# A change to a kernel

A Trainium2 kernel in Tile for eight cores. Each change is traced through the code before it is run; then its result is given, and at the end why.

## The inputs

From the reference program:

~~~python
D_MODEL = 1024
BATCH = 1
SEQ = 256
DEPTH = 1
DEC_BATCH = 1
DEC_SEQ = 2048
PAST_LEN = 128
D_MIX = D_MODEL
N_MIXERS = 4
D_BRANCH = D_MIX // N_MIXERS
N_GROUPS = 4
D_GROUP = D_BRANCH // N_GROUPS
POOL_WINDOWS = (2, 4, 8, 16)
CHUNK = 128
GRID_W = 64
NA_KH_MAX = 8
NA_KW = 16
N_IN_SLICES = 11
D_IN = N_IN_SLICES * D_BRANCH
RMS_EPS = 1e-6
LN_EPS = 1e-5
kernel_name = "hybrid_parallel_group_encoder"
_first_inputs = setup_float32
_narrow_inputs = setup_float32
_drawn_inputs = setup_float32
def setup_float32(seed: int = 0) -> dict:
    key = jax.random.key(0)
    ks = jax.random.split(key, 17)
    f32 = jnp.float32
    n = lambda k, s: jax.random.normal(k, s, f32)
    return {
        "x_prompt": n(ks[0], (BATCH, SEQ, D_MODEL)),
        "x_sample": n(ks[1], (DEC_BATCH, DEC_SEQ, D_MODEL)),
        "c_prompt": n(ks[2], (BATCH, D_MODEL)),
        "c_sample": n(ks[3], (DEC_BATCH, D_MODEL)),
        "norm_g": 1.0 + 0.02 * n(ks[4], (DEPTH, D_MODEL)),
        "w_ada": n(ks[5], (DEPTH, D_MODEL, 3 * D_MODEL)) * (0.5 * D_MODEL ** -0.5),
        "b_ada": 0.02 * n(ks[6], (DEPTH, 3 * D_MODEL)),
        "w_in": n(ks[7], (DEPTH, D_MODEL, D_IN)) * D_MODEL ** -0.5,
        "w_out": n(ks[8], (DEPTH, D_MIX, D_MODEL)) * D_MIX ** -0.5,
        "pool_w": n(ks[9], (DEPTH, N_GROUPS, D_GROUP, D_GROUP)) * D_GROUP ** -0.5,
        "pool_scale": 1.0 + 0.02 * n(ks[10], (DEPTH, D_BRANCH)),
        "sgu_norm_g": 1.0 + 0.02 * n(ks[11], (DEPTH, D_BRANCH)),
        "sgu_w": n(ks[12], (DEPTH, N_GROUPS, CHUNK, CHUNK)) * CHUNK ** -0.5,
        "sgu_b": 1.0 + 0.02 * n(ks[13], (DEPTH, N_GROUPS, CHUNK)),
        "fnet_w": n(ks[14], (DEPTH, N_GROUPS, D_GROUP, D_GROUP)) * D_GROUP ** -0.5,
        "na_rpb": 0.1 * n(ks[15], (DEPTH, N_GROUPS, 2 * NA_KH_MAX - 1, 2 * NA_KW - 1)),
        "final_norm_g": 1.0 + 0.02 * n(ks[16], (D_MODEL,)),
    }
def setup_float32(seed=0):
    import zlib
    import numpy as np
    out = dict(_first_inputs(seed))
    spreads = {}
    factors = {'norm_g': 8.0,
     'b_ada': 4.513,
     'pool_scale': 8.0,
     'sgu_norm_g': 8.0,
     'sgu_b': 8.0,
     'na_rpb': 8.0,
     'final_norm_g': 2.864}
    for name, (base, spread) in spreads.items():
        noise = np.random.default_rng([zlib.crc32(name.encode()), seed]).standard_normal(out[name].shape)
        drawn = base * np.exp(spread * noise) if base else spread * noise
        out[name] = __import__('jax').numpy.asarray(drawn.astype(out[name].dtype))
    for name, factor in factors.items():
        out[name] = (out[name] * factor).astype(out[name].dtype)
    return out
def setup_float32(seed=0):
    out = dict(_narrow_inputs(seed))
    wider = {'pool_scale': 4.62,
     'sgu_norm_g': 6.08,
     'sgu_b': 6.27,
     'na_rpb': 7.51,
     'final_norm_g': 3.37}
    for name, times in wider.items():
        mean = out[name].mean()
        out[name] = (mean + times * (out[name] - mean)).astype(out[name].dtype)
    return out
def setup_float32(seed=0):
    import zlib
    import numpy as np
    out = dict(_drawn_inputs(seed))
    spreads = {}
    factors = {}
    for name, (base, spread) in spreads.items():
        noise = np.random.default_rng([zlib.crc32(name.encode()), seed]).standard_normal(out[name].shape)
        drawn = base * np.exp(spread * noise) if base else spread * noise
        out[name] = __import__('jax').numpy.asarray(drawn.astype(out[name].dtype))
    for name, factor in factors.items():
        out[name] = (out[name] * factor).astype(out[name].dtype)
    return out
def setup_inputs():
    return {k: jnp.asarray(v).astype(jnp.bfloat16) for k, v in setup_float32(0).items()}
~~~

## The kernel

This version passes the check below. Parts that the changes do not touch are left out, as marked.

~~~python
import numpy as np
import ml_dtypes
from concourse import mybir
import concourse.bass as bass
from concourse.libnrt import PhysicalAddress, get_dma_mask_from_physical, logical_to_physical_core_id
BF = mybir.dt.bfloat16
F32 = mybir.dt.float32
AF = mybir.ActivationFunctionType
ALU = mybir.AluOpType
AX = ("core_a", "core_b", "hbm")
G8 = [list(range(8))]
NEG = -1.0e30
# ... lines 13 to 15 left out
    return np.ascontiguousarray(np.asarray(a, dtype=np.float64).astype(np.float32)).astype(ml_dtypes.bfloat16)
def _tables():
# ... lines 18 to 20 left out
    lt = np.arange(8)[None, :, None]
    l = lt * 128 + p
    par, m = np.meshgrid(np.arange(2), np.arange(128), indexing="ij")
    ct = np.zeros((8, 128, 8, 2, 256))
# ... lines 25 to 50 left out
    for i in range(8):
        for g, w in enumerate((2, 4, 8, 16)):
            for L, n, o in ((2048, 256, 0), (256, 32, 256)):
                tt = n * i + np.arange(n)
                lo = np.clip(tt - w // 2, 0, L)
                hi = np.clip(tt - w // 2 + w, 0, L)
                ic[i, 64 * (g % 2):64 * (g % 2) + 64, g // 2, o:o + n] = 1.0 / (hi - lo)
    cm = np.zeros((128, 2, 40))
    for half in range(2):
        cc = 32 * half + 31 - np.arange(32)
# ... lines 61 to 64 left out
        cm[:, half] = np.tile(mm[:, (0 if half == 0 else 24):(40 if half == 0 else 64)], (4, 1))
# ... lines 66 to 73 left out
def kernel(tc, ins, outs):
    nc = tc.nc
    T = {k: nc.inline_tensor(v, name="tab_" + k) for k, v in _tables().items()}
    pid = nc.partition_id()
    POOLE = [mybir.EngineType.Pool]
    def popc(m):
        return bin(m).count("1")
    def phys(arm, rank):
# ... lines 82 to 91 stand in the diff
                   for s in range(8) for e in plan(s) if e[0] == r)
    import contextlib
    es = contextlib.ExitStack()
    with es:
        es.enter_context(tc.manual_schedule())
        sb = es.enter_context(tc.sbuf_pool(name="sb", bufs=1))
        wk = es.enter_context(tc.sbuf_pool(name="wk", bufs=2))
        ps = es.enter_context(tc.psum_pool(name="ps", bufs=8))
        def S(name, shape, dt=BF):
            return sb.tile(shape, dt, name=name)
        def P(shape, dt=F32, name="pb"):
            return ps.tile(shape, dt, name=name, tag="bank")
        xe = S("xe", [128, 2, 8, 256])
        wada = xe[:].rearrange("p a b c -> p (a b c)")[:, 0:3072].rearrange("p (k c) -> p k c", k=8)
        cvec = S("cvec", [128, 2, 8])
# ... lines 107 to 119 stand in the diff
        nc.gpsimd.dma_start(out=xt[48:56, 2, :], in_=ins["x_sample"][0, bass.ds((pid * 256 + 2040) % 2048, 8), :])
# ... lines 121 to 143 stand in the diff
        cmask = blob[:, 36:116].rearrange("p (h c) -> p h c", h=2)
        cs64 = blob[:, 116:372].rearrange("p (f c) -> p f c", f=2)
        icnt = blob[:, 372:948].rearrange("p (a c) -> p a c", a=2)
        dftp = blob[:, 948:1076].rearrange("p (l f c) -> p l f c", l=2, f=2)
# ... lines 148 to 150 left out
        for h in range(4):
            src = scr[0:1, 0:1]
            src = bass.AP(tensor=src.tensor, offset=src.offset + 64 - 24 + 465 * h, ap=[[1, 32], [31, 15], [1, 48]])
            nc.sync.dma_start(out=rtab[32 * h:32 * h + 32], in_=src)
        mhalf = S("mhalf", [128, 1], F32)
# ... lines 156 to 171 stand in the diff
        csil = S("csil", [128, 2, 8])
        nc.vector.scalar_tensor_tensor(out=csil[:], in0=cth[:], scalar=1.0, in1=cvec[:], op0=ALU.add, op1=ALU.mult)
        nc.vector.tensor_scalar(out=csil[:], in0=csil[:], scalar1=0.5, scalar2=None, op0=ALU.mult)
        mps = P([128, 3, 2])
        for t in range(3):
            for k in range(8):
# ... lines 178 to 219 stand in the diff
        nc.vector.scalar_tensor_tensor(out=amul[:], in0=modv[:, 8:16, :], scalar=1.0,
                                       in1=cols[:, 0:8].rearrange("p (k o) -> p k o", o=1).broadcast_to([128, 8, 2]),
# ... lines 222 to 234 stand in the diff
        bias = S("bias", [128, 4, 2, 8, 40])
        for a in range(4):
            nc.gpsimd.tensor_copy(out=bias[:, a], in_=btab[:, :, 3:11, :])
        nc.gpsimd.tensor_copy(out=pbias[:, :, bass.ds((pid % 2) * 24, 40)], in_=btab[:, bass.ds(pid % 2, 1), bass.ds(7 - pid // 2, 4), :].rearrange("p o r c -> p (o r) c"))
        def proj_ch(s, ct, n=288):
            p_ = P([128, 512])
            for k in range(8):
                nc.tensor.matmul(p_[:, 0:n], win[s][:, k, ct * 128:(ct + 1) * 128], hT[:, k, 0:n], start=(k == 0), stop=(k == 7))
            return p_
        def proj_tok(s, t):
            p_ = P([128, 512])
            for k in range(8):
                nc.tensor.matmul(p_[:, 0:256], hT[:, k, t * 128:t * 128 + 128], win[s][:, k, :], start=(k == 0), stop=(k == 7))
            return p_
        prm = P([128, 3, 2, 32])
        def proj_prm(i, s):
# ... lines 251 to 351 stand in the diff
                if hi <= lo:
                    continue
                v = bias[:, a, :, lo:hi, :]
# ... lines 355 to 363 stand in the diff
                nc.tensor.matmul(gps[:, k * 128:(k + 1) * 128], gb[:, 4 * hf + k, 0:1].broadcast_to([128, 128]), ident[:], start=True, stop=True)
            nc.scalar.copy(out=gB[:, hf * 512:(hf + 1) * 512], in_=gps[:])
        for ct in range(2):
            p_ = proj_ch(D_Q, ct)
            for hh in range(2):
                sl = slice(64 * hh, 64 * hh + 64)
                src = p_[sl, 0:288].rearrange("p (t q) -> p t q", q=32)[:, :, ::-1]
                if hh:
# ... lines 372 to 387 stand in the diff
            p_ = proj_ch(A_IN, ct, 320)
            nc.scalar.copy(out=abuf[:, ct, 8:264], in_=p_[:, 0:256])
            nc.scalar.copy(out=abufp[:, ct, 8:40], in_=p_[:, 256:288])
            nc.vector.tensor_tensor(out=abufp[:, ct, 0:8], in0=p_[:, 288:296], in1=hmask[:, 0:8], op=ALU.mult)
# ... lines 392 to 397 stand in the diff
            W = n + 16
            s2 = wk.tile([128, 2, 272], BF, name="s2")
            s4 = wk.tile([128, 2, 272], BF, name="s4")
            s8 = wk.tile([128, 272], BF, name="s8")
# ... lines 402 to 412 left out
        yT = S("yT", [128, 8, 288])
# ... lines 414 to 418 left out
        def f_gate(s, nm, ct):
            p_ = proj_ch(s, ct)
            def fin_():
                th = wk.tile([128, 288], BF, name="th")
                nc.scalar.activation(out=th[:], in_=p_[:, 0:288], func=AF.Tanh, scale=0.5)
                nc.vector.scalar_tensor_tensor(out=sg[nm][:, ct, :], in0=th[:], scalar=1.0, in1=p_[:, 0:288], op0=ALU.add, op1=ALU.mult)
                if nm == "b" and ct == 1:
                    nc.vector.tensor_tensor(out=u[:], in0=u[:], in1=sg["b"][:], op=ALU.mult)
# ... lines 427 to 434 stand in the diff
            if tiles[j] is None:
# ... lines 436 to 449 stand in the diff
            sc = wk.tile([128, 320], F32, name="sc")
            nm_ = wk.tile([128, 1], F32, name="nm_")
            fl = lambda ap: ap.rearrange("p r c -> p (r c)")
# ... lines 453 to 457 left out
            nc.vector.tensor_scalar(out=dg[:], in0=ident[:], scalar1=sm[:], scalar2=None, op0=ALU.mult)
            st_[j] = dg
        def att_tr(j):
# ... lines 461 to 470 stand in the diff
            pts = wk.tile([128, 4, 128], BF, name="pts")
            (nc.scalar.copy if j % 2 else nc.vector.tensor_copy)(out=pts[:, 0:nb], in_=pt[:, 0:nb])
            st_[j] = pts
        def att_pv(j):
            pts = st_[j]
            if tiles[j] is None:
# ... lines 477 to 483 stand in the diff
                return
            a, half = tiles[j]
            if half == 0:
                opst[a] = P([128, 2, 2, 64])
            ops = opst[a]
            vv = vE if a % 2 == 0 else vO
            for ct in range(2):
                for b in range(4):
                    nc.tensor.matmul(ops[:, ct, half, :], vv[:, a // 2 + b, ct * 128:(ct + 1) * 128], pts[:, b, ct * 64:ct * 64 + 64], start=(b == 0), stop=(b == 3))
            if half == 1:
# ... lines 494 to 555 stand in the diff
            nc.vector.scalar_tensor_tensor(out=yT[:, ct, :], in0=p_[:, 0:288], scalar=pscale[:, ct:ct + 1], in1=sg["a"][:, ct, :], op0=ALU.mult, op1=ALU.mult)
        for ct in range(2):
            p_ = P([128, 512])
            for f in range(2):
# ... lines 560 to 567 stand in the diff
            fs = wk.tile([128, 4], F32, name="fs")
            for c in range(2):
                nc.scalar.activation(out=junk[0:n, c * 512:(c + 1) * 512], in_=halves[c], func=AF.Square, accum_out=fs[0:n, c:c + 1])
# ... lines 571 to 582 left out
        nc.vector.tensor_tensor(out=rp[:], in0=po[:], in1=gb[:, :, 1:2].broadcast_to([128, 8, 32]), op=ALU.mult)
        nc.vector.tensor_tensor(out=rpb[:], in0=rp[:], in1=xpT[:], op=ALU.add)
        pot = P([32, 8, 128], BF)
# ... lines 586 to 591 stand in the diff
            for c in range(2):
                cs = slice(c * 512, (c + 1) * 512)
                p_ = P([128, 512])
# ... lines 595 to 598 left out
        with tc.collective(replica_groups=G8, shared_outs=gl, sems=3) as cc:
            for i in range(3):
# ... lines 601 to 604 left out
                for arm in tc.SwitchCoreId(POOLE, n=128):
                    r = arm.logical % 8
                    if i == 0:
                        send(cc, arm, 0, finp[32 * (r % 4):32 * (r % 4) + 32, r // 4, :], fo[2][0:32, :], cc.sems[0])
                    elif r:
                        send(cc, arm, 0, fin[i - 1][:, r, :], fo[i - 1], cc.sems[i])
            for i in range(3):
                for arm in tc.SwitchCoreId(POOLE, n=128):
                    if arm.logical % 8 == 0:
                        inc = sum(popc(get_dma_mask_from_physical(phys(arm, s_).phys, arm.pa.phys)) for s_ in range(0 if i == 0 else 1, 8))
                        cc.wait_inc(cc.sems[i], inc, acquire=[gl[i]])
# ... lines 616 to 620 left out
~~~

## The check

Each version is built for the chip and then run in the instruction-level simulator with its race detector on. The run must end, and the outputs must be finite and agree with the reference within bounds. A version can fail by a data race, a semaphore race, a deadlock, NaN or inf, wrong values, a read of memory that it has not written, or a refusal by the build. The simulator fills memory that was never written with NaN and refuses most reads of bytes that still belong to an earlier tile. Tile gives a tile its slot at its first write; tiles of one tag take their slots in the order in which the code first writes them, while other ready work may be reordered; a deadlock over slots is found when the kernel is built.

## Change 1, to the kernel above

~~~diff
--- before.py
+++ after.py
@@ -82,10 +82,11 @@
         base = arm.logical - arm.logical % 8
         return PhysicalAddress.from_phys(
             logical_to_physical_core_id(base + rank, arm.pa.node_id, trn_type="TRN2"), arm.pa.node_id)
-    def send(cc, arm, d, dst, src, sem):
+    def send(cc, arm, d, dst, src, sem, local=None):
         t = phys(arm, d)
-        cc.remote_dma(dst, src, remote_sem=sem, pid=t.pnc, routing_id=t.rid,
-                      dma_engine_mask=get_dma_mask_from_physical(arm.pa.phys, t.phys))
+        m = get_dma_mask_from_physical(arm.pa.phys, t.phys)
+        cc.remote_dma(dst, src, remote_sem=sem, pid=t.pnc, routing_id=t.rid, dma_engine_mask=m, local_sem=local)
+        return popc(m)
     def expect(arm, plan):
         r = arm.logical % 8
         return sum(popc(get_dma_mask_from_physical(phys(arm, s).phys, arm.pa.phys))
@@ -107,13 +108,12 @@
         xt = S("xt", [128, 3, 1024])
         bada = S("bada", [1, 384])
         wsrc = ins["w_ada"][0].rearrange("(p k) c -> p k c", k=8)
-        nc.sync.dma_start(out=wada[:, 0:4], in_=wsrc[:, 0:4])
         nc.scalar.dma_start(out=cvec[:, 0, :], in_=ins["c_sample"][0].rearrange("(p k) -> p k", k=8))
         nc.scalar.dma_start(out=cvec[:, 1, :], in_=ins["c_prompt"][0].rearrange("(p k) -> p k", k=8))
+        nc.sync.dma_start(out=wada[:, 0:4], in_=wsrc[:, 0:4])
+        nc.sync.dma_start(out=xt[:, 0, :], in_=ins["x_sample"][0, bass.ds(pid * 256, 128), :])
         nc.sync.dma_start(out=wada[:, 4:8], in_=wsrc[:, 4:8])
-        nc.scalar.dma_start(out=xt[:, 0, :], in_=ins["x_sample"][0, bass.ds(pid * 256, 128), :])
-        nc.scalar.dma_start(out=xt[:, 1, :], in_=ins["x_sample"][0, bass.ds(pid * 256 + 128, 128), :])
-        nc.sync.dma_start(out=bada[:], in_=ins["b_ada"][:, :])
+        nc.sync.dma_start(out=xt[:, 1, :], in_=ins["x_sample"][0, bass.ds(pid * 256 + 128, 128), :])
         nc.gpsimd.dma_start(out=xt[0:32, 2, :], in_=ins["x_prompt"][0, bass.ds(pid * 32, 32), :])
         nc.gpsimd.dma_start(out=xt[32:40, 2, :], in_=ins["x_prompt"][0, bass.ds((pid * 32 + 248) % 256, 8), :])
         nc.gpsimd.dma_start(out=xt[40:48, 2, :], in_=ins["x_prompt"][0, bass.ds((pid * 32 + 32) % 256, 8), :])
@@ -121,23 +121,24 @@
         nc.gpsimd.dma_start(out=xt[56:64, 2, :], in_=ins["x_sample"][0, bass.ds((pid * 256 + 256) % 2048, 8), :])
         ident = S("ident", [128, 128])
         nc.sync.dma_start(out=ident[:], in_=T["ident"][:, :])
+        nc.sync.dma_start(out=bada[:], in_=ins["b_ada"][:, :])
         rows = S("rows", [12, 128])
         nc.sync.dma_start(out=rows[0:8], in_=ins["norm_g"][0].rearrange("(k p) -> k p", p=128))
+        winb = S("winb", [128, 4, 8, 256])
+        A_IN, A_G, B_U, B_V, B_G, C_IN, C_G, D_Q, D_K, D_V, D_G = range(11)
+        ORDER = (D_K, D_V, C_IN, B_V, D_Q, A_IN, B_U, D_G, B_G, A_G, C_G)
+        win = {s: winb[:, i % 4] for i, s in enumerate(ORDER)}
+        def load_win(s):
+            nc.sync.dma_start(out=win[s], in_=ins["w_in"][0][:, s * 256:(s + 1) * 256].rearrange("(k p) c -> p k c", p=128))
+        load_win(D_K)
         nc.sync.dma_start(out=rows[8:10], in_=ins["pool_scale"][0].rearrange("(k p) -> k p", p=128))
         nc.sync.dma_start(out=rows[10:12], in_=ins["sgu_norm_g"][0].rearrange("(k p) -> k p", p=128))
-        winb = S("winb", [128, 6, 8, 256])
-        A_IN, A_G, B_U, B_V, B_G, C_IN, C_G, D_Q, D_K, D_V, D_G = range(11)
-        ORDER = (C_IN, B_V, D_V, D_K, D_Q, A_IN, B_U, B_G, D_G, A_G, C_G)
-        win = {s: winb[:, i % 6] for i, s in enumerate(ORDER)}
-        def load_win(s):
-            nc.sync.dma_start(out=win[s], in_=ins["w_in"][0][:, s * 256:(s + 1) * 256].rearrange("(k p) c -> p k c", p=128))
-        load_win(C_IN)
         scr = nc.dram_tensor("rpb_scr", [1, 2048], BF)
         zz = S("zz", [1, 128])
-        nc.gpsimd.memset(zz[:], 0.0)
-        nc.sync.dma_start(out=scr[0:1, 64:1924], in_=ins["na_rpb"].rearrange("o h a b -> o (h a b)"))
-        nc.sync.dma_start(out=scr[0:1, 0:64], in_=zz[0:1, 0:64])
-        nc.sync.dma_start(out=scr[0:1, 1924:2048], in_=zz[0:1, 0:124])
+        nc.vector.memset(zz[:], 0.0)
+        nc.gpsimd.dma_start(out=scr[0:1, 64:1924], in_=ins["na_rpb"].rearrange("o h a b -> o (h a b)"))
+        pad = scr[0:1, 0:1]
+        nc.gpsimd.dma_start(out=bass.AP(tensor=pad.tensor, offset=pad.offset, ap=[[2048, 1], [1924, 2], [1, 64]]), in_=zz[0:1, :].rearrange("o (a b) -> o a b", a=2))
         blob = S("blob", [128, 1076])
         nc.sync.dma_start(out=blob[:], in_=T["blob"][bass.ds(pid, 1)].rearrange("o p c -> (o p) c"))
         hmask = blob[:, 0:32]
@@ -156,16 +157,18 @@
         nc.vector.memset(mhalf[:], -0.5)
         ones = S("ones", [1, 2])
         nc.vector.memset(ones[:], 1.0)
+        dmy = S("dmy", [1, 2])
+        nc.scalar.activation(out=dmy[:], in_=ones[:], func=AF.Gelu_apprx_tanh)
         bdw = S("bdw", [128, 2, 2, 128])
-        nc.gpsimd.memset(bdw[:], 0.0)
+        nc.vector.memset(bdw[:], 0.0)
         qbd = S("qbd", [128, 2, 9, 4, 32])
-        nc.gpsimd.memset(qbd[:], 0.0)
+        nc.vector.memset(qbd[:], 0.0)
         pbias = S("pbias", [128, 4, 64])
-        nc.gpsimd.memset(pbias[:], NEG)
+        nc.vector.memset(pbias[:], NEG)
         pbufs = []
         for i in range(4):
             pb = S("pb%d" % i, [128, 8, 64])
-            nc.gpsimd.memset(pb[:], 0.0)
+            nc.vector.memset(pb[:], 0.0)
             pbufs.append(pb)
         cth = S("cth", [128, 2, 8])
         nc.scalar.activation(out=cth[:], in_=cvec[:], func=AF.Tanh, scale=0.5)
@@ -178,42 +181,74 @@
                 nc.tensor.matmul(mps[:, t, :], wada[:, k, t * 128:(t + 1) * 128], csil[:, :, k], start=(k == 0), stop=False)
             nc.tensor.matmul(mps[:, t, :], bada[0:1, t * 128:(t + 1) * 128], ones[:], start=False, stop=True)
         mod_s = S("mod_s", [128, 3, 2], F32)
-        nc.vector.tensor_copy(out=mod_s[:], in_=mps[:])
         junk = S("junk", [128, 1024])
+        junk2 = S("junk2", [128, 1024])
         ssq = S("ssq", [128, 3], F32)
         rstd = S("rstd", [128, 3], F32)
         xn = S("xn", [128, 3, 1024])
-        hraw = S("hraw", [128, 8, 320])
-        xpT = S("xpT", [128, 8, 32])
+        NTOK = (128, 128, 64)
+        nc.scalar.activation(out=junk[:], in_=xt[:, 0], func=AF.Square, accum_out=ssq[:, 0:1])
+        nc.vector.tensor_tensor_reduce(out=junk2[:], in0=xt[:, 1], in1=xt[:, 1], scale=1.0, scalar=0.0, op0=ALU.mult, op1=ALU.add, accum_out=ssq[:, 1:2])
+        nc.scalar.activation(out=junk[0:64], in_=xt[0:64, 2], func=AF.Square, accum_out=ssq[0:64, 2:3])
         for t in range(3):
-            n = 128 if t < 2 else 64
-            nc.scalar.activation(out=junk[0:n], in_=xt[0:n, t], func=AF.Square, accum_out=ssq[0:n, t:t + 1])
+            n = NTOK[t]
             nc.vector.tensor_scalar(out=rstd[0:n, t:t + 1], in0=ssq[0:n, t:t + 1], scalar1=1.0 / 1024, scalar2=1e-6, op0=ALU.mult, op1=ALU.add)
             nc.gpsimd.tensor_tensor(out=rstd[0:n, t:t + 1], in0=rstd[0:n, t:t + 1], in1=mhalf[0:n], op=ALU.pow)
+        nc.vector.tensor_copy(out=mod_s[:], in_=mps[:])
+        modl = S("modl", [128, 8, 6], F32)
+        landx = S("landx", [128, 8, 512])
+        vE = S("vE", [128, 6, 256])
+        kT = [S("kT%d" % ct, [128, 12, 64]) for ct in range(2)]
+        landkp = S("landkp", [128, 8, 64])
+        landpp = S("landpp", [128, 2, 768])
+        kp = S("kp", [128, 2, 32])
+        gx = S("gx", [128, 2, 256])
+        pp = S("pp", [32, 3, 256])
+        halo = [ap for tl in (kT[0], kT[1]) for ap in (tl[:, 0:4, :], tl[:, 8:12, :])] + [vE[:, 0:2, :], vE[:, 4:6, :]]
+        def plan_m(r):
+            return [((r + j) % 8, modl[:, r, :], mod_s[:].rearrange("p t i -> p (t i)")) for j in range(8)]
+        def plan_kv(r):
+            out = []
+            for d in range(8):
+                prv = d - 1 if d else 1
+                nxt = d + 1 if d < 7 else 6
+                for src_rank, s0 in ((prv, 0), (nxt, 8)):
+                    if src_rank == r:
+                        for ct in range(2):
+                            out.append((d, kT[ct][:, s0:s0 + 4, :], kT[ct][:, 4:8, :]))
+                        out.append((d, vE[:, s0 // 2:s0 // 2 + 2, :], vE[:, 2:4, :]))
+            for j in range(8):
+                out.append(((r + j) % 8, landkp[:, r, :], kp[:].rearrange("p a b -> p (a b)")))
+            return out
+        def plan_x(r):
+            return [((r + j) % 8, landx[:, r, :], gx[:].rearrange("p t c -> p (t c)")) for j in range(8)]
+        def plan_p(r):
+            return [((r + j) % 8, landpp[32 * (r % 4):32 * (r % 4) + 32, r // 4, :], pp[:].rearrange("p a b -> p (a b)")) for j in range(8)]
+        ces = es.enter_context(contextlib.ExitStack())
+        coll = ces.enter_context(tc.collective(replica_groups=G8, shared_outs=[modl[:], landx[:], landkp[:], landpp[:]] + halo, sems=5))
+        def exchange(plan, sem, acq):
+            for arm in tc.SwitchCoreId(POOLE, n=128):
+                r = arm.logical % 8
+                sent[arm.logical] = sent.get(arm.logical, 0) + sum(send(coll, arm, d, dst, src, sem, coll.sems[4]) for d, dst, src in plan(r))
+                coll.wait_inc(sem, expect(arm, plan), acquire=acq)
+        sent = {}
+        exchange(plan_m, coll.sems[0], [modl[:]])
+        modv = modl[:].rearrange("p r (t i) -> p (r t) i", i=2)
+        tpA = [P([128, 4, 256], BF), P([128, 4, 256], BF)]
+        tpB = P([128, 8, 64], BF)
+        for t in range(3):
+            n = NTOK[t]
             nc.vector.tensor_scalar(out=xn[0:n, t], in0=xt[0:n, t], scalar1=rstd[0:n, t:t + 1], scalar2=None, op0=ALU.mult)
-            tp = P([128, 8, 128], BF)
+        for t in range(3):
+            n = NTOK[t]
             for k in range(8):
-                nc.tensor.transpose(tp[:, k, 0:n], xn[0:n, t, k * 128:(k + 1) * 128], ident[0:n, 0:n])
-            nc.vector.tensor_copy(out=hraw[:, :, t * 128:t * 128 + n], in_=tp[:, :, 0:n])
+                dst = tpA[k // 4][:, k % 4, t * 128:(t + 1) * 128] if t < 2 else tpB[:, k, :]
+                nc.tensor.transpose(dst, xn[0:n, t, k * 128:(k + 1) * 128], ident[0:n, 0:n])
         cps = P([128, 16], BF)
-        nc.tensor.transpose(cps[:, 0:12], rows[:], ident[0:12, 0:12])
+        nc.tensor.transpose(cps[:, 0:8], rows[0:8], ident[0:8, 0:8])
         cols = S("cols", [128, 16], F32)
-        nc.vector.tensor_copy(out=cols[:, 0:12], in_=cps[:, 0:12])
-        pscale = cols[:, 8:10]
-        sgug = cols[:, 10:12]
-        xpp = P([128, 8, 32], BF)
-        for k in range(8):
-            nc.tensor.transpose(xpp[:, k, :], xt[0:32, 2, k * 128:(k + 1) * 128], ident[0:32, 0:32])
-        nc.scalar.copy(out=xpT[:], in_=xpp[:])
-        modl = S("modl", [128, 8, 6], F32)
-        plan_m = lambda r: [((r + j) % 8, modl[:, r, :], mod_s[:].rearrange("p t i -> p (t i)")) for j in range(8)]
-        with tc.collective(replica_groups=G8, shared_outs=[modl[:]], sems=1) as cc:
-            for arm in tc.SwitchCoreId(POOLE, n=128):
-                for d, dst, src in plan_m(arm.logical % 8):
-                    send(cc, arm, d, dst, src, cc.sems[0])
-                cc.wait_inc(cc.sems[0], expect(arm, plan_m), acquire=[modl[:]])
-        modv = modl[:].rearrange("p r (t i) -> p (r t) i", i=2)
-        for s in ORDER[1:6]:
+        nc.vector.tensor_copy(out=cols[:, 0:8], in_=cps[:, 0:8])
+        for s in ORDER[1:4]:
             nc.vector.tensor_copy(out=win[s][0:1, 0, 0:1], in_=modl[0:1, 7, 0:1])
             load_win(s)
         amul = S("amul", [128, 8, 2], F32)
@@ -222,13 +257,14 @@
                                        op0=ALU.add, op1=ALU.mult)
         hT = S("hT", [128, 8, 320])
         for k in range(8):
+            src = tpA[k // 4][:, k % 4, :]
             if k % 2 == 0:
-                nc.vector.tensor_scalar(out=hT[:, k, 0:256], in0=hraw[:, k, 0:256], scalar1=amul[:, k, 0:1], scalar2=modv[:, k, 0:1], op0=ALU.mult, op1=ALU.add)
+                nc.vector.tensor_scalar(out=hT[:, k, 0:256], in0=src, scalar1=amul[:, k, 0:1], scalar2=modv[:, k, 0:1], op0=ALU.mult, op1=ALU.add)
             else:
-                nc.scalar.activation(out=hT[:, k, 0:256], in_=hraw[:, k, 0:256], func=AF.Identity, scale=amul[:, k, 0:1], bias=modv[:, k, 0:1])
+                nc.scalar.activation(out=hT[:, k, 0:256], in_=src, func=AF.Identity, scale=amul[:, k, 0:1], bias=modv[:, k, 0:1])
         for lo, hi, idx in ((256, 304, 1), (304, 320, 0)):
             n = hi - lo
-            nc.vector.tensor_tensor(out=hT[:, :, lo:hi], in0=hraw[:, :, lo:hi], in1=amul[:, :, idx:idx + 1].broadcast_to([128, 8, n]), op=ALU.mult)
+            nc.vector.tensor_tensor(out=hT[:, :, lo:hi], in0=tpB[:, :, lo - 256:hi - 256], in1=amul[:, :, idx:idx + 1].broadcast_to([128, 8, n]), op=ALU.mult)
             nc.vector.tensor_tensor(out=hT[:, :, lo:hi], in0=hT[:, :, lo:hi], in1=modv[:, 0:8, idx:idx + 1].broadcast_to([128, 8, n]), op=ALU.add)
         for half in range(2):
             nc.gpsimd.tensor_tensor(out=btab[:, half], in0=rtab[:, :, 8 - 8 * half:48 - 8 * half], in1=cmask[:, half:half + 1, :].broadcast_to([128, 15, 40]), op=ALU.add)
@@ -251,101 +287,19 @@
             for ct in range(2):
                 for k in range(8):
                     nc.tensor.matmul(prm[:, i, ct, :], win[s][:, k, ct * 128:(ct + 1) * 128], hT[:, k, 256:288], start=(k == 0), stop=(k == 7))
-        gx = S("gx", [128, 2, 256])
+        for ct in range(2):
+            p_ = proj_ch(D_K, ct)
+            nc.scalar.copy(out=kT[ct][:, 4:8, :].rearrange("p s c -> p (s c)"), in_=p_[:, 0:256])
+            nc.vector.tensor_copy(out=kp[:, ct, :], in_=p_[:, 256:288])
+        load_win(D_Q)
         for t in range(2):
-            p_ = proj_tok(C_IN, t)
-            nc.scalar.copy(out=gx[:, t, :], in_=p_[:, 0:256])
-        proj_prm(0, C_IN)
+            p_ = proj_tok(D_V, t)
+            nc.scalar.copy(out=vE[:, 2 + t, :], in_=p_[:, 0:256])
+        exchange(plan_kv, coll.sems[1], halo + [landkp[:]])
+        proj_prm(1, D_V)
+        load_win(A_IN)
         sguw = S("sguw", [128, 4, 128])
         nc.sync.dma_start(out=sguw[:], in_=ins["sgu_w"][0].rearrange("h p q -> p h q"))
-        load_win(B_U)
-        gv = S("gv", [128, 3, 256], F32)
-        for t in range(2):
-            p_ = proj_tok(B_V, t)
-            nc.scalar.activation(out=gv[:, t], in_=p_[:, 0:256], func=AF.Gelu_apprx_tanh)
-        proj_prm(1, B_V)
-        for which, nm in ((0, "pool_w"), (1, "fnet_w")):
-            for h in range(2):
-                nc.sync.dma_start(out=bdw[64 * h:64 * h + 64, which, :, 64 * h:64 * h + 64],
-                                  in_=ins[nm][0].rearrange("(ct h) c d -> h c ct d", h=2)[h])
-        load_win(B_G)
-        vown = S("vown", [128, 2, 256])
-        for t in range(2):
-            p_ = proj_tok(D_V, t)
-            nc.scalar.copy(out=vown[:, t, :], in_=p_[:, 0:256])
-        proj_prm(2, D_V)
-        bB = S("bB", [128, 2, 128])
-        for h in range(4):
-            nc.sync.dma_start(out=bB[64 * (h % 2):64 * (h % 2) + 64, h // 2, :], in_=ins["sgu_b"][0, h:h + 1, :].broadcast_to([64, 128]))
-        load_win(D_G)
-        prs = S("prs", [128, 3, 2, 32])
-        nc.vector.tensor_copy(out=prs[:], in_=prm[:])
-        prt = P([32, 3, 2, 128], BF)
-        for i in range(3):
-            for ct in range(2):
-                nc.tensor.transpose(prt[:, i, ct, :], prs[:, i, ct, :], ident[:])
-        pp = S("pp", [32, 2, 256])
-        nc.vector.tensor_copy(out=pp[:, 0, :], in_=prt[:, 0].rearrange("p a b -> p (a b)"))
-        nc.vector.tensor_copy(out=pp[:, 1, :], in_=prt[:, 2].rearrange("p a b -> p (a b)"))
-        nc.scalar.activation(out=gv[0:32, 2], in_=prt[:, 1].rearrange("p a b -> p (a b)"), func=AF.Gelu_apprx_tanh)
-        kown = S("kown", [128, 2, 256])
-        kp = S("kp", [128, 2, 32])
-        for ct in range(2):
-            p_ = proj_ch(D_K, ct)
-            nc.scalar.copy(out=kown[:, ct, :], in_=p_[:, 0:256])
-            nc.vector.tensor_copy(out=kp[:, ct, :], in_=p_[:, 256:288])
-        load_win(A_G)
-        vnt = S("vnt", [128, 3, 256])
-        mv = S("mv", [128, 3, 2], F32)
-        lrs = S("lrs", [128, 3], F32)
-        for t in range(3):
-            n = 128 if t < 2 else 32
-            st = wk.tile([128, 6], F32, name="st")
-            nc.vector.bn_stats(out=st[0:n], in_=gv[0:n, t])
-            nc.vector.bn_aggr(out=mv[0:n, t], in_=st[0:n])
-            nc.vector.tensor_scalar(out=lrs[0:n, t:t + 1], in0=mv[0:n, t, 1:2], scalar1=1e-5, scalar2=None, op0=ALU.add)
-        landx = S("landx", [128, 8, 512])
-        vE = S("vE", [128, 6, 256])
-        kT = [S("kT%d" % ct, [128, 12, 64]) for ct in range(2)]
-        landkp = S("landkp", [128, 8, 64])
-        landpp = S("landpp", [128, 2, 512])
-        landvn = S("landvn", [128, 256])
-        def plan_x(r):
-            return [((r + j) % 8, landx[:, r, :], gx[:].rearrange("p t c -> p (t c)")) for j in range(8)]
-        def plan_na(r):
-            out = []
-            for d in range(8):
-                prv = d - 1 if d else 1
-                nxt = d + 1 if d < 7 else 6
-                for src_rank, s0 in ((prv, 0), (d, 4), (nxt, 8)):
-                    if src_rank == r:
-                        out.append((d, vE[:, s0 // 2:s0 // 2 + 2, :], vown[:]))
-                        for ct in range(2):
-                            out.append((d, kT[ct][:, s0:s0 + 4, :], kown[:, ct, :].rearrange("p (s c) -> p s c", s=4)))
-            for j in range(8):
-                out.append(((r + j) % 8, landpp[32 * (r % 4):32 * (r % 4) + 32, r // 4, :], pp[:].rearrange("p a b -> p (a b)")))
-            for j in range(8):
-                out.append(((r + j) % 8, landkp[:, r, :], kp[:].rearrange("p a b -> p (a b)")))
-            for j in range(4):
-                out.append((4 * (r // 4) + (r + j) % 4, landvn[32 * (r % 4):32 * (r % 4) + 32, :], vnt[0:32, 2, :]))
-            return out
-        lands_na = [kT[0][:], kT[1][:], vE[:], landkp[:], landpp[:], landvn[:]]
-        with tc.collective(replica_groups=G8, shared_outs=[landx[:]] + lands_na, sems=2) as cc:
-            for arm in tc.SwitchCoreId(POOLE, n=128):
-                for d, dst, src in plan_x(arm.logical % 8):
-                    send(cc, arm, d, dst, src, cc.sems[0])
-            for t in range(3):
-                n = 128 if t < 2 else 32
-                nc.gpsimd.tensor_tensor(out=lrs[0:n, t:t + 1], in0=lrs[0:n, t:t + 1], in1=mhalf[0:n], op=ALU.pow)
-                nc.vector.tensor_scalar(out=vnt[0:n, t, :], in0=gv[0:n, t], scalar1=mv[0:n, t, 0:1], scalar2=lrs[0:n, t:t + 1], op0=ALU.subtract, op1=ALU.mult)
-            for arm in tc.SwitchCoreId(POOLE, n=128):
-                for d, dst, src in plan_na(arm.logical % 8):
-                    send(cc, arm, d, dst, src, cc.sems[1])
-                cc.wait_inc(cc.sems[1], expect(arm, plan_na), acquire=lands_na)
-                cc.wait_inc(cc.sems[0], expect(arm, plan_x), acquire=[landx[:]])
-        vO = S("vO", [128, 5, 256])
-        nc.gpsimd.dma_start(out=vO[0:64], in_=vE[64:128, 0:5, :])
-        nc.gpsimd.dma_start(out=vO[64:128], in_=vE[0:64, 1:6, :])
         nc.vector.tensor_copy(out=sel[:], in_=blob[:, 32:36])
         for a in range(4):
             for lo, hi, d0, c0 in ((0, 4 - a, 11, 0), (8 - a, 8, 3 - a, 2)):
@@ -355,9 +309,55 @@
                 nc.vector.tensor_scalar(out=v, in0=v, scalar1=sel[:, c0 + 1:c0 + 2], scalar2=None, op0=ALU.mult)
                 for half in range(2):
                     nc.vector.scalar_tensor_tensor(out=bias[:, a, half, lo:hi, :], in0=btab[:, half, d0:d0 + hi - lo, :], scalar=sel[:, c0:c0 + 1], in1=bias[:, a, half, lo:hi, :], op0=ALU.mult, op1=ALU.add)
+        for t in range(2):
+            p_ = proj_tok(C_IN, t)
+            nc.scalar.copy(out=gx[:, t, :], in_=p_[:, 0:256])
+        exchange(plan_x, coll.sems[2], [landx[:]])
+        proj_prm(0, C_IN)
+        load_win(B_U)
+        gv = S("gv", [128, 3, 256], F32)
+        for t in range(2):
+            p_ = proj_tok(B_V, t)
+            nc.scalar.activation(out=gv[:, t], in_=p_[:, 0:256], func=AF.Gelu_apprx_tanh)
+        proj_prm(2, B_V)
+        load_win(D_G)
+        for which, nm in ((0, "pool_w"), (1, "fnet_w")):
+            for h in range(2):
+                nc.sync.dma_start(out=bdw[64 * h:64 * h + 64, which, :, 64 * h:64 * h + 64],
+                                  in_=ins[nm][0].rearrange("(ct h) c d -> h c ct d", h=2)[h])
+        bB = S("bB", [128, 2, 128])
+        for h in range(4):
+            nc.sync.dma_start(out=bB[64 * (h % 2):64 * (h % 2) + 64, h // 2, :], in_=ins["sgu_b"][0, h:h + 1, :].broadcast_to([64, 128]))
+        prs = S("prs", [128, 3, 2, 32])
+        nc.vector.tensor_copy(out=prs[:], in_=prm[:])
+        prt = P([32, 3, 2, 128], BF)
+        for i in range(3):
+            for ct in range(2):
+                nc.tensor.transpose(prt[:, i, ct, :], prs[:, i, ct, :], ident[:])
+        nc.scalar.activation(out=gv[0:32, 2], in_=prt[:, 2].rearrange("p a b -> p (a b)"), func=AF.Gelu_apprx_tanh)
+        nc.vector.tensor_copy(out=pp[:, 0:2, :].rearrange("p a b -> p (a b)"), in_=prt[:, 0:2].rearrange("p a b c -> p (a b c)"))
+        vnt = S("vnt", [128, 2, 256])
+        mv = S("mv", [128, 3, 2], F32)
+        lrs = S("lrs", [128, 3], F32)
+        for t in range(3):
+            n = 128 if t < 2 else 32
+            st = wk.tile([128, 6], F32, name="st")
+            nc.vector.bn_stats(out=st[0:n], in_=gv[0:n, t])
+            nc.vector.bn_aggr(out=mv[0:n, t], in_=st[0:n])
+            nc.vector.tensor_scalar(out=lrs[0:n, t:t + 1], in0=mv[0:n, t, 1:2], scalar1=1e-5, scalar2=None, op0=ALU.add)
+            nc.gpsimd.tensor_tensor(out=lrs[0:n, t:t + 1], in0=lrs[0:n, t:t + 1], in1=mhalf[0:n], op=ALU.pow)
+        for t in (2, 0, 1):
+            n = 128 if t < 2 else 32
+            dst = vnt[:, t, :] if t < 2 else pp[:, 2, :]
+            nc.vector.tensor_scalar(out=dst, in0=gv[0:n, t], scalar1=mv[0:n, t, 0:1], scalar2=lrs[0:n, t:t + 1], op0=ALU.subtract, op1=ALU.mult)
+        exchange(plan_p, coll.sems[3], [landpp[:]])
+        vO = S("vO", [128, 5, 256])
+        nc.gpsimd.dma_start(out=vO[0:64], in_=vE[64:128, 0:5, :])
+        nc.gpsimd.dma_start(out=vO[64:128], in_=vE[0:64, 1:6, :])
         gb = S("gb", [128, 8, 2])
         nc.vector.tensor_scalar(out=gb[:], in0=modv[:, 16:24, :], scalar1=0.5, scalar2=None, op0=ALU.mult)
-        gB = hraw[:].rearrange("p a b -> p (a b)")[:, 0:1024]
+        gBt = S("gBt", [128, 1024])
+        gB = gBt[:]
         for hf in range(2):
             gps = P([128, 512])
             for k in range(4):
@@ -372,16 +372,7 @@
                     nc.scalar.mul(out=qbd[sl, ct, :, 2 * ct + hh, :], in_=src, mul=0.125)
                 else:
                     nc.vector.tensor_scalar(out=qbd[sl, ct, :, 2 * ct + hh, :], in0=src, scalar1=0.125, scalar2=None, op0=ALU.mult)
-        load_win(C_G)
-        wout = S("wout", [128, 8, 1024])
-        dft = S("dft", [128, 8, 2, 256])
-        fng = S("fng", [128, 1024])
-        dsrc = T["dft"][bass.ds(pid, 1)].rearrange("o p a b c -> (o p) a b c")
-        for i in range(4):
-            nc.sync.dma_start(out=wout[:, 2 * i:2 * i + 2], in_=ins["w_out"][0].rearrange("(k p) c -> p k c", p=128)[:, 2 * i:2 * i + 2])
-        for i in range(2):
-            nc.sync.dma_start(out=dft[:, 4 * i:4 * i + 4], in_=dsrc[:, 4 * i:4 * i + 4])
-        nc.sync.dma_start(out=fng[:], in_=ins["final_norm_g"][:].rearrange("(o d) -> o d", o=1).broadcast_to([128, 1024]))
+        load_win(B_G)
         abuf = S("abuf", [128, 2, 272])
         abufp = S("abufp", [128, 2, 48])
         for ct in range(2):
@@ -392,6 +383,26 @@
             nc.vector.tensor_tensor(out=abufp[:, ct, 40:48], in0=p_[:, 296:304], in1=hmask[:, 8:16], op=ALU.mult)
             nc.vector.tensor_tensor(out=abuf[:, ct, 0:8], in0=p_[:, 304:312], in1=hmask[:, 16:24], op=ALU.mult)
             nc.vector.tensor_tensor(out=abuf[:, ct, 264:272], in0=p_[:, 312:320], in1=hmask[:, 24:32], op=ALU.mult)
+        load_win(A_G)
+        xpT = S("xpT", [128, 8, 32])
+        wout = S("wout", [128, 8, 1024])
+        dft = S("dft", [128, 8, 2, 256])
+        fng = S("fng", [128, 1024])
+        dsrc = T["dft"][bass.ds(pid, 1)].rearrange("o p a b c -> (o p) a b c")
+        for i in range(4):
+            nc.sync.dma_start(out=wout[:, 2 * i:2 * i + 2], in_=ins["w_out"][0].rearrange("(k p) c -> p k c", p=128)[:, 2 * i:2 * i + 2])
+        for i in range(2):
+            nc.sync.dma_start(out=dft[:, 4 * i:4 * i + 4], in_=dsrc[:, 4 * i:4 * i + 4])
+        nc.sync.dma_start(out=fng[:], in_=ins["final_norm_g"][:].rearrange("(o d) -> o d", o=1).broadcast_to([128, 1024]))
+        xpp = P([128, 8, 32], BF)
+        for k in range(8):
+            nc.tensor.transpose(xpp[:, k, :], xt[0:32, 2, k * 128:(k + 1) * 128], ident[0:32, 0:32])
+        nc.scalar.copy(out=xpT[:], in_=xpp[:])
+        cps2 = P([128, 16], BF)
+        nc.tensor.transpose(cps2[:, 0:12], rows[:], ident[0:12, 0:12])
+        nc.vector.tensor_copy(out=cols[:, 8:12], in_=cps2[:, 8:12])
+        pscale = cols[:, 8:10]
+        sgug = cols[:, 10:12]
         pl = S("pl", [128, 2, 288])
         g_ = nc.gpsimd
         for buf, n, o in ((abuf, 256, 0), (abufp, 32, 256)):
@@ -427,8 +438,10 @@
             return fin_
         for ct in range(2):
             f_bu(ct)()
-        fill = [lambda ct=ct, s=s, nm=nm: f_gate(s, nm, ct) for s, nm in ((B_G, "b"), (D_G, "d"), (A_G, "a"), (C_G, "c")) for ct in range(2)]
-        tiles = [(a, half) for a in range(4) for half in range(2)] + [None]
+        load_win(C_G)
+        fill = [lambda ct=ct, s=s, nm=nm: f_gate(s, nm, ct) for s, nm in ((D_G, "d"), (B_G, "b"), (A_G, "a"), (C_G, "c")) for ct in range(2)]
+        ppb = S("ppb", [128, 4, 64])
+        tiles = [None] + [(a, half) for a in (0, 2, 1, 3) for half in range(2)]
         st_ = {}
         opst = {}
         def att_scores(j):
@@ -436,14 +449,14 @@
                 s_ps = P([128, 4, 64])
                 for ct in range(2):
                     nc.tensor.matmul(s_ps[:], qbd[:, ct, 8].rearrange("p h q -> p (h q)"), landkp[:, :, ct * 32:ct * 32 + 32], start=(ct == 0), stop=(ct == 1))
-                bb, W, pb = pbias[:], 256, pbufs[j % 4][:, 0:4, :]
+                bb, W, pb = pbias[:], 256, ppb[:]
             else:
                 a, half = tiles[j]
                 kc0 = 24 * half
                 s_ps = P([128, 8, 40])
                 for ct in range(2):
-                    nc.tensor.matmul(s_ps[:], qbd[:, ct, j].rearrange("p h q -> p (h q)"), kT[ct][:, a:a + 8, kc0:kc0 + 40], start=(ct == 0), stop=(ct == 1))
-                bb, W, pb = bias[:, a, half], 320, pbufs[half * 2 + a % 2][:, :, kc0:kc0 + 40]
+                    nc.tensor.matmul(s_ps[:], qbd[:, ct, 2 * a + half].rearrange("p h q -> p (h q)"), kT[ct][:, a:a + 8, kc0:kc0 + 40], start=(ct == 0), stop=(ct == 1))
+                bb, W, pb = bias[:, a, half], 320, pbufs[half * 2 + a // 2][:, :, kc0:kc0 + 40]
             st_[j] = (s_ps, bb, W, pb)
         def att_softmax(j):
             s_ps, bb, W, pb = st_[j]
@@ -461,10 +474,10 @@
             dg = st_[j]
             nb = 2 if tiles[j] is None else 4
             if tiles[j] is None:
-                pb = pbufs[j % 4]
+                pb = ppb
             else:
                 a, half = tiles[j]
-                pb = pbufs[half * 2 + a % 2]
+                pb = pbufs[half * 2 + a // 2]
             pt = P([128, 4, 128])
             for b in range(nb):
                 nc.tensor.matmul(pt[:, b, :], pb[:, 2 * b:2 * b + 2, :].rearrange("p r c -> p (r c)"), dg[:], start=True, stop=True)
@@ -477,7 +490,7 @@
                 ops = P([128, 2, 64])
                 for ct in range(2):
                     for b in range(2):
-                        nc.tensor.matmul(ops[:, ct, :], landpp[:, b, 256 + ct * 128:256 + (ct + 1) * 128], pts[:, b, ct * 64:ct * 64 + 64], start=(b == 0), stop=(b == 1))
+                        nc.tensor.matmul(ops[:, ct, :], landpp[:, b, 256 + ct * 128:384 + ct * 128], pts[:, b, ct * 64:ct * 64 + 64], start=(b == 0), stop=(b == 1))
                 for hh in range(2):
                     sl = slice(64 * hh, 64 * hh + 64)
                     nc.vector.tensor_tensor(out=yT[sl, 6:8, 256:288], in0=ops[sl, :, 32 * hh:32 * hh + 32][:, :, ::-1], in1=sg["d"][sl, :, 256:288], op=ALU.mult)
@@ -494,62 +507,71 @@
                 for hh in range(2):
                     sl = slice(64 * hh, 64 * hh + 64)
                     nc.vector.tensor_tensor(out=yT[sl, 6:8, a * 64:a * 64 + 64].rearrange("p c (h q) -> p c h q", q=32), in0=ops[sl, :, :, 32 * hh:32 * hh + 32][:, :, :, ::-1], in1=sg["d"][sl, :, a * 64:a * 64 + 64].rearrange("p c (h q) -> p c h q", q=32), op=ALU.mult)
+        lx = landx[:].rearrange("p r (t c) -> p (r t) c", t=2)
+        cw = S("cw", [128, 2, 2, 128])
+        sc_s = float(1.0 / np.sqrt(2048.0 * 64.0))
+        sc_p = float(1.0 / np.sqrt(256.0 * 64.0))
+        pq = S("pq", [128, 2, 2, 288])
+        def f_fold():
+            nc.vector.tensor_tensor(out=xe[:, 0], in0=lx[:, 0:8, :], in1=lx[:, 8:16, :], op=ALU.add)
+            nc.vector.tensor_tensor(out=xe[:, 1], in0=lx[:, 0:8, :], in1=lx[:, 8:16, :], op=ALU.subtract)
+        def f_cw():
+            cwps = P([128, 2, 2, 128])
+            for f in range(2):
+                for ct in range(2):
+                    nc.tensor.matmul(cwps[:, f, ct, :], cs64[:, f, :], bdw[:, 1, ct, :], start=True, stop=True)
+            nc.scalar.copy(out=cw[:], in_=cwps[:])
+        def f_dft(ct, f):
+            p_ = P([128, 512])
+            for par in range(2):
+                for lt in range(8):
+                    nc.tensor.matmul(p_[:, par * 128:(par + 1) * 128], xe[:, par, lt, ct * 128:(ct + 1) * 128], dft[:, lt, f, par * 128:(par + 1) * 128], start=(lt == 0), stop=(lt == 7))
+            for lt in range(2):
+                nc.tensor.matmul(p_[:, 256:288], landpp[:, lt, ct * 128:(ct + 1) * 128], dftp[:, lt, f, :], start=(lt == 0), stop=(lt == 1))
+            def fin_():
+                nc.scalar.mul(out=pq[:, f, ct, 0:256], in_=p_[:, 0:256], mul=sc_s)
+                nc.scalar.mul(out=pq[:, f, ct, 256:288], in_=p_[:, 256:288], mul=sc_p)
+            return fin_
+        swT = S("swT", [128, 4, 128])
+        swTp = S("swTp", [128, 4, 32])
+        bBp = S("bBp", [128, 2, 32])
+        landvn = S("landvn", [128, 256])
+        def f_sgu0():
+            swps = P([128, 4, 128], BF)
+            for h in range(4):
+                nc.tensor.transpose(swps[:, h, :], sguw[:, h, :], ident[:])
+            nc.scalar.copy(out=swT[:], in_=swps[:])
+            nc.vector.tensor_copy(out=swTp[:], in_=swT[:, :, bass.ds((pid % 4) * 32, 32)])
+            nc.vector.tensor_copy(out=bBp[:], in_=bB[:, :, bass.ds((pid % 4) * 32, 32)])
+            nc.vector.tensor_copy(out=landvn[:], in_=landpp[:, bass.ds(pid // 4, 1), 512:768].rearrange("p o c -> p (o c)"))
+        def f_sgu(ct):
+            p_ = P([128, 2, 256])
+            q_ = P([128, 64])
+            for t in range(2):
+                nc.tensor.matmul(p_[:, t, :], vnt[:, t, ct * 128:(ct + 1) * 128], swT[:, 2 * ct:2 * ct + 2, :], start=True, stop=True)
+            nc.tensor.matmul(q_[:], landvn[:, ct * 128:(ct + 1) * 128], swTp[:, 2 * ct:2 * ct + 2, :], start=True, stop=True)
+            def fin_():
+                for hh in range(2):
+                    sl = slice(64 * hh, 64 * hh + 64)
+                    nc.vector.scalar_tensor_tensor(out=yT[sl, 2 + ct, 0:256].rearrange("p (t q) -> p t q", t=2), in0=p_[sl, :, hh * 128:hh * 128 + 128], scalar=sgug[sl, ct:ct + 1], in1=bB[sl, ct:ct + 1, :].broadcast_to([64, 2, 128]), op0=ALU.mult, op1=ALU.add)
+                    nc.vector.scalar_tensor_tensor(out=yT[sl, 2 + ct, 256:288], in0=q_[sl, hh * 32:hh * 32 + 32], scalar=sgug[sl, ct:ct + 1], in1=bBp[sl, ct, :], op0=ALU.mult, op1=ALU.add)
+                nc.vector.tensor_tensor(out=yT[:, 2 + ct, :], in0=yT[:, 2 + ct, :], in1=u[:, ct, :], op=ALU.mult)
+            return fin_
+        extra = {1: [f_sgu0], 2: [f_fold, f_cw], 4: [lambda: f_sgu(0)], 5: [lambda: f_sgu(1)], 7: [lambda: f_dft(0, 0)], 8: [lambda: f_dft(0, 1)], 9: [lambda: f_dft(1, 0)], 10: [lambda: f_dft(1, 1)]}
         NT = len(tiles)
         for j in range(NT + 2):
             if j < NT:
                 att_scores(j)
                 att_softmax(j)
-            fe = fill[j]() if j < len(fill) else None
+            fe = [fill[j]()] if j < len(fill) else []
+            fe += [g() for g in extra.get(j, [])]
             if 1 <= j <= NT:
                 att_tr(j - 1)
-            if fe:
-                fe()
+            for f in fe:
+                if f:
+                    f()
             if 2 <= j:
                 att_pv(j - 2)
-        lx = landx[:].rearrange("p r (t c) -> p (r t) c", t=2)
-        nc.vector.tensor_tensor(out=xe[:, 0], in0=lx[:, 0:8, :], in1=lx[:, 8:16, :], op=ALU.add)
-        nc.vector.tensor_tensor(out=xe[:, 1], in0=lx[:, 0:8, :], in1=lx[:, 8:16, :], op=ALU.subtract)
-        cwps = P([128, 2, 2, 128])
-        for f in range(2):
-            for ct in range(2):
-                nc.tensor.matmul(cwps[:, f, ct, :], cs64[:, f, :], bdw[:, 1, ct, :], start=True, stop=True)
-        cw = S("cw", [128, 2, 2, 128])
-        nc.scalar.copy(out=cw[:], in_=cwps[:])
-        sc_s = float(1.0 / np.sqrt(2048.0 * 64.0))
-        sc_p = float(1.0 / np.sqrt(256.0 * 64.0))
-        pq = S("pq", [128, 2, 2, 288])
-        for ct in range(2):
-            for f in range(2):
-                p_ = P([128, 512])
-                for par in range(2):
-                    for lt in range(8):
-                        nc.tensor.matmul(p_[:, par * 128:(par + 1) * 128], xe[:, par, lt, ct * 128:(ct + 1) * 128], dft[:, lt, f, par * 128:(par + 1) * 128], start=(lt == 0), stop=(lt == 7))
-                for lt in range(2):
-                    nc.tensor.matmul(p_[:, 256:288], landpp[:, lt, ct * 128:(ct + 1) * 128], dftp[:, lt, f, :], start=(lt == 0), stop=(lt == 1))
-                nc.scalar.mul(out=pq[:, f, ct, 0:256], in_=p_[:, 0:256], mul=sc_s)
-                nc.scalar.mul(out=pq[:, f, ct, 256:288], in_=p_[:, 256:288], mul=sc_p)
-        swps = P([128, 4, 128], BF)
-        for h in range(4):
-            nc.tensor.transpose(swps[:, h, :], sguw[:, h, :], ident[:])
-        swT = S("swT", [128, 4, 128])
-        nc.scalar.copy(out=swT[:], in_=swps[:])
-        swTp = S("swTp", [128, 4, 32])
-        nc.vector.tensor_copy(out=swTp[:], in_=swT[:, :, bass.ds((pid % 4) * 32, 32)])
-        bBp = S("bBp", [128, 2, 32])
-        nc.vector.tensor_copy(out=bBp[:], in_=bB[:, :, bass.ds((pid % 4) * 32, 32)])
-        for ct in range(2):
-            for t in range(3):
-                n = 128 if t < 2 else 32
-                p_ = P([128, 512])
-                if t < 2:
-                    nc.tensor.matmul(p_[:, 0:256], vnt[:, t, ct * 128:(ct + 1) * 128], swT[:, 2 * ct:2 * ct + 2, :], start=True, stop=True)
-                else:
-                    nc.tensor.matmul(p_[:, 0:64], landvn[:, ct * 128:(ct + 1) * 128], swTp[:, 2 * ct:2 * ct + 2, :], start=True, stop=True)
-                for hh in range(2):
-                    sl = slice(64 * hh, 64 * hh + 64)
-                    bsrc = bB[sl, ct, :] if t < 2 else bBp[sl, ct, :]
-                    nc.vector.scalar_tensor_tensor(out=yT[sl, 2 + ct, t * 128:t * 128 + n], in0=p_[sl, hh * n:hh * n + n], scalar=sgug[sl, ct:ct + 1], in1=bsrc, op0=ALU.mult, op1=ALU.add)
-        nc.vector.tensor_tensor(out=yT[:, 2:4, :], in0=yT[:, 2:4, :], in1=u[:], op=ALU.mult)
         for ct in range(2):
             p_ = P([128, 512])
             nc.tensor.matmul(p_[:, 0:288], bdw[:, 0, ct, :], pl[:, ct, :], start=True, stop=True)
@@ -560,8 +582,8 @@
                 nc.tensor.matmul(p_[:, 0:288], cw[:, f, ct, :], pq[:, f, ct, :], start=(f == 0), stop=(f == 1))
             nc.vector.tensor_tensor(out=yT[:, 4 + ct, 0:256].rearrange("p (m r) -> p r m", r=2), in0=p_[:, 0:256].rearrange("p (r m) -> p r m", r=2), in1=sg["c"][:, ct, 0:256].rearrange("p (m r) -> p r m", r=2), op=ALU.mult)
             nc.vector.tensor_tensor(out=yT[:, 4 + ct, 256:288], in0=p_[:, 256:288], in1=sg["c"][:, ct, 256:288], op=ALU.mult)
-        fin = [wout[:], winb[:].rearrange("p a b c -> p (a b c)")[:, 0:8192].rearrange("p (r d) -> p r d", r=8)]
-        finp = winb[:, 4].rearrange("p a b -> p (a b)").rearrange("p (t d) -> p t d", t=2)
+        fin = [wout[:], winb[:].rearrange("p a b c -> p (a b c)").rearrange("p (r d) -> p r d", r=8)]
+        finp = hT[:].rearrange("p a b -> p (a b)")[:, 0:2048].rearrange("p (t d) -> p t d", t=2)
         fo = [xn[:, t] for t in range(3)]
         KO = (0, 1, 2, 3, 6, 7, 4, 5)
         def out_norm(t, halves, n):
@@ -586,6 +608,10 @@
         for j in range(8):
             nc.tensor.transpose(pot[:, j, :], rpb[:, j, :], ident[:])
         potf = pot[:].rearrange("p a b -> p (a b)")
+        for arm in tc.SwitchCoreId(POOLE, n=128):
+            r = arm.logical % 8
+            coll.wait_inc(coll.sems[4], sent[arm.logical], acquire_for_writing=[mod_s[:], kp[:], gx[:], pp[:], kT[0][:, 4:8, :], kT[1][:, 4:8, :], vE[:, 2:4, :]], block_collective=True)
+        ces.close()
         gl = [finp, fin[0], fin[1]]
         halves = [[], []]
         for t in range(2):
~~~

### Trace

1. The diff, in order.
- `send` gains `local`, passes `local_sem` and returns `popc(m)`.
- Input loads are reordered. `winb` goes from 6 to 4 slots under a new `ORDER`.
- The `scr` pads become one DMA, the memsets move to Vector, and a `dmy` Gelu is added.
- Statistics use `junk2`. `hraw` is replaced by PSUM `tpA`, `tpB`.
- One collective `coll` with five semaphores replaces two. Own K/V are written into `kT`, `vE`, and the normalised prompt rows travel in `pp`/`landpp`.
- `gBt`, `ppb` and `cps2` are new; `xpT` moves.
- Attention runs the prompt first and then a = 0, 2, 1, 3. SGU and DFT work is interleaved with it.
- `finp` moves to `hT`. A final wait on `coll.sems[4]` precedes `ces.close()`.

2. Does the pad DMA leave bytes of `scr` that are read later? The AP `[[2048,1],[1924,2],[1,64]]` writes 0..63 and 1924..1987, and the bias write covers 64..1923. The `rtab` read starts at 40+465h; with h=3 its last element is 1435+31+14*31+47 = 1947. Elements from 1988 upward are unwritten and unread.

3. Window slots: D_K 0, D_V 1, C_IN 2, B_V 3, D_Q 0, A_IN 1, B_U 2, D_G 3, B_G 0, A_G 1, C_G 2.
- `load_win(D_Q)` follows both D_K projections.
- `load_win(A_IN)` follows `proj_prm(1, D_V)`, `load_win(B_U)` follows `proj_prm(0, C_IN)`, and `load_win(D_G)` follows `proj_prm(2, B_V)`.
- B_G follows D_Q's last read, A_G follows A_IN, and C_G follows `f_bu`.
Every load is written after the old slot's last reader and before the new name's first reader, so the tracked access history orders both sides.

4. Norm statistics. ACT writes `ssq` columns 0 and 2 (64 rows), Vector writes column 1, and the loop reads exactly 128, 128 and 64 rows. `tensor_tensor_reduce` takes `xt[:, 1]` twice, both inputs in the same quadrant, with an F32 accumulator. Nothing printed shows it to be illegal.

5. PSUM transposes. `tpA[i]` is 4*256*2 = 2048 bytes, one bank; `tpB` is 8*64*2 = 1024 bytes. Could later transposes spoil earlier ones? The Trainium skill's PSUM page says a 2-byte transpose overwrites and clears only bits; the aligned even runs land where addressed. All runs here are 128 or 64 long at even starts. ACT and Vector read one `tpA` bank for odd and even k, and same-bank pairs of engines are serialised. The halo reads at `lo - 256` span 0..47 and 48..63, all written.

6. `cols[:, 0:8]` comes from `cps`, before `amul`. `cols[:, 8:12]` comes from `cps2`, before `pscale` and `sgug` are used by the SGU and pool work. `xpT` is written before `rpb` reads it.

7. `prm` groups are written in order 1, 0, 2, each finishing its k = 0..7 chain before the next begins in that bank. A later `start` clears bits, not finished data. `prt[:, 0:2]` gives C_IN and D_V, and `prt[:, 2]` gives B_V after Gelu. `pp` is 3*256 = 768 elements and `landpp[..., r//4, :]` is 768. The readers use 0..255 (DFT), 256..511 (`256 + ct * 128:384 + ct * 128`) and 512..767 (`landvn`). `landvn` picks `pid // 4`, whose 128 partitions hold ranks 4*(pid//4) to +3, the same rows the removed `plan_na` sent.

8. K/V exchange. Rank 0 has prv = nxt = 1, rank 3 has 2 and 4, rank 7 has 6 twice. Each receiver gets slots 0:4 and 8:12 from neighbours; 4:8 is written locally by ACT before `exchange(plan_kv, ...)`. Could a remote halo write collide with the local centre write? Their bytes are disjoint, and `halo` names only 0:4, 8:12 and `vE` rows 0:2, 4:6. Readers come after the `acquire=acq` wait. That closes it.

9. Semaphores. `sems[0]` to `sems[3]` each serve one plan, and `expect` sums every sender's engines, so a wait passes only at the full count. `sems[4]` takes all local completions: 8+8+8+8 broadcasts plus up to nine K/V pieces, waited once for the whole `sent[arm.logical]` after the last send. No partial wait exists that other increments could fill. Whether `local_sem` counts one per engine is not printed; `return popc(m)` treats it as the remote one is treated.

10. Can the exchanges deadlock across cores? All cores run m, kv, x, p in one order and send before waiting. On Pool, `bias` and `pbias` copies precede the kv exchange, and the `lrs` pow comes after x. The x send needs `gx` from ACT, which needs no later Pool work. The p exchange needs `lrs`, already issued. The SP loads wait only on work preceding them in code.

11. PSUM slots in the loop: could eight run out? At j=5, before the finishes, the unreleased tiles are `opst` (one), the gate's `p_`, and SGU's `p_` and `q_`. `s_ps` has its reader issued already, and `pt` is copied at once. That makes about six live, below eight. At j=7 there is one gate bank and one DFT bank, which is fewer. No cycle.

12. Order inside the loop. The fills are d0, d1, b0, b1, a0, a1, c0, c1. `att_pv(0)` at j=2 reads `sg["d"]`, finished at j=1. `u` is multiplied in b1's finish at j=3; `f_sgu(0)` runs at j=4. `f_fold` at j=2 precedes the first `f_dft` at j=7, and `f_dft(1, 1)` runs at j=10, the last trip since NT+2 = 11.

13. Probability buffers. `pbufs[half * 2 + a // 2]` keeps each buffer with one half, so columns outside `kc0:kc0+40` stay at the memset zero. The prompt has `ppb`, all 256 columns written. The score index `2 * a + half` matches the old j.

14. Final landings. `winb` is now 4*8*256 = 8192 elements, exactly `fin[1]`; `hT` has 2560 against the 2048 of `finp`. `hT`'s readers all precede the last collective, which declares it shared. SBUF falls: `winb` loses 8192 bytes and `hraw` 5120, while `junk2` and `gBt` add 2048 each.

15. No fault emerges. The riskiest new access is the neighbour write into `kT`/`vE` beside local centre writes under one long collective. The disjoint `halo` slices and the `acquire` on `sems[1]` close it. What remains open is the builder's handling of `coll` across so much other work. The forecast is a pass.

Verdict before the run: it passes the check (chance of passing: 71 in 100).

### Result

The version passed the check.

## Why change 1 passed

A near version deadlocked:

~~~text
concourse.bass_interp.DeadlockException: Deadlock detected!
 Core 4 deadlocked waiting for Sem105 (collective_4_88), sem=456 is_ge 7296 in instruction I-8090
 Core 4 deadlocked waiting for Sem118 (DVE_88), sem=159 is_ge 165 in instruction I-7199
 Core 1
~~~

From that version to this one:

~~~diff
--- before.py
+++ after.py
@@ -230,7 +230,7 @@
             for arm in tc.SwitchCoreId(POOLE, n=128):
                 r = arm.logical % 8
-                sent[r] += sum(send(coll, arm, d, dst, src, sem, coll.sems[4]) for d, dst, src in plan(r))
+                sent[arm.logical] = sent.get(arm.logical, 0) + sum(send(coll, arm, d, dst, src, sem, coll.sems[4]) for d, dst, src in plan(r))
                 coll.wait_inc(sem, expect(arm, plan), acquire=acq)
-        sent = [0] * 8
+        sent = {}
         exchange(plan_m, coll.sems[0], [modl[:]])
         modv = modl[:].rearrange("p r (t i) -> p (r t) i", i=2)
@@ -441,4 +441,5 @@
         load_win(C_G)
         fill = [lambda ct=ct, s=s, nm=nm: f_gate(s, nm, ct) for s, nm in ((D_G, "d"), (B_G, "b"), (A_G, "a"), (C_G, "c")) for ct in range(2)]
+        ppb = S("ppb", [128, 4, 64])
         tiles = [None] + [(a, half) for a in (0, 2, 1, 3) for half in range(2)]
         st_ = {}
@@ -449,5 +450,5 @@
                 for ct in range(2):
                     nc.tensor.matmul(s_ps[:], qbd[:, ct, 8].rearrange("p h q -> p (h q)"), landkp[:, :, ct * 32:ct * 32 + 32], start=(ct == 0), stop=(ct == 1))
-                bb, W, pb = pbias[:], 256, pbufs[3][:, 0:4, :]
+                bb, W, pb = pbias[:], 256, ppb[:]
             else:
                 a, half = tiles[j]
@@ -474,5 +475,5 @@
             nb = 2 if tiles[j] is None else 4
             if tiles[j] is None:
-                pb = pbufs[3]
+                pb = ppb
             else:
                 a, half = tiles[j]
@@ -610,5 +611,5 @@
         for arm in tc.SwitchCoreId(POOLE, n=128):
             r = arm.logical % 8
-            coll.wait_inc(coll.sems[4], sent[r], acquire_for_writing=[mod_s[:], kp[:], gx[:], pp[:], kT[0][:, 4:8, :], kT[1][:, 4:8, :], vE[:, 2:4, :]], block_collective=True)
+            coll.wait_inc(coll.sems[4], sent[arm.logical], acquire_for_writing=[mod_s[:], kp[:], gx[:], pp[:], kT[0][:, 4:8, :], kT[1][:, 4:8, :], vE[:, 2:4, :]], block_collective=True)
         ces.close()
         gl = [finp, fin[0], fin[1]]
~~~

The near version breaks at the key of the send count. `tc.SwitchCoreId(POOLE, n=128)` traces 128 arms, and with `r = arm.logical % 8` sixteen arms share each `r`. Each core runs only one arm.

The near version adds into `sent[r]`, so the last wait asks for the sends of all sixteen arms. Its message shows this: "sem=456 is_ge 7296", and 16 × 456 = 7296. The count also fits core 4's plans: four broadcasts of 8 sends and 6 neighbour sends make 38, and 456 / 38 = 12 increments per send on average (that split is inferred).

The line that keeps it right is `sent[arm.logical] = sent.get(arm.logical, 0) + sum(...)`, read back by `coll.wait_inc(coll.sems[4], sent[arm.logical], ..., block_collective=True)`. Each arm then waits for its own sends.

The other differing lines, `ppb` in place of `pbufs[3]`, change no semaphore total and are not what the message reports. They remove a separate fault in values: the prompt would fill columns 0 to 23 of `pbufs[3]`, which the tiles with half = 1 and a = 2 or 3 need to stay zero (step 13). The near version stopped before its outputs could show it.

The deciding rule is that a `wait_inc` with `block_collective=True` is an executed Pool wait, so a total that never arrives stops the engine. The DVE line, 159 against 165 in I-7199, is likely a dependent stall; the message does not name the pair.

On a chip. No chip run of this version is shown, and a pass in the simulator leaves that open.

The trace in hindsight. The forecast was right. Step 9 decided it, but only partly: it quotes `sent[arm.logical]` and the whole count, yet never tests that sixteen of the 128 arms share one `r`, the risk the near version met.

Step 11 is false where it lists "`opst` (one)" at j=5 before the finishes: `att_pv(2)` closed a = 0 at j=4, and a = 2 opens only at the end of j=5, so none is open and five tiles live. Six is reached at j=4, still below eight.

The result settles two open doubts for the simulator: step 9's guess that `local_sem` counts like the remote one, and step 15's about the long collective. Step 4's unprinted operand rule passed the build.

To carry over. When a change accumulates a semaphore total while tracing `SwitchCoreId` arms, check that the key separates every arm, because each core runs one arm and an executed wait on a total summed over several arms never ends.
